# A change to a kernel

A Trainium2 kernel in raw Bass. Each change is traced through the code before it is run; then its result is given, and at the end why.

## The inputs

From the reference program:

~~~python
D_MODEL = 1024
BATCH = 1
SEQ = 256
DEPTH = 2
N_MIXERS = 2
HEAD_DIM = 64
N_HEADS = D_MODEL // HEAD_DIM
ATTN_WIDTH = N_HEADS * HEAD_DIM
ROPE_THETA = 10000.0
NORM_EPS = 1e-6
NSA_KV_HEADS = 2
NSA_GROUP = N_HEADS // NSA_KV_HEADS
NSA_KV_WIDTH = NSA_KV_HEADS * HEAD_DIM
NSA_BRANCHES = 3
CMP_LEN = 32
CMP_STRIDE = 16
CMP_HIDDEN = 256
SLC_LEN = 64
SLC_TOP = 16
WIN_LEN = 512
NSA_IN = ATTN_WIDTH + 6 * NSA_KV_WIDTH + ATTN_WIDTH + NSA_BRANCHES * N_HEADS
SLC_Q_BLOCK = 32
WIN_Q_BLOCK = 128
DIL_PATTERNS = ((128, 1), (512, 4), (2048, 16))
DIL_GROUP_HEADS = (N_HEADS - 2 * (N_HEADS // 3), N_HEADS // 3, N_HEADS // 3)
DIL_IN = 4 * ATTN_WIDTH
DIL_Q_BLOCK = 32
DEPTH_2 = 1
CONV_A_WIDTH = 512
CONV_A_K = 3
DN_HEADS = 8
DN_DK = 128
DN_DV = 128
DN_CONV_K = 5
CHUNK = 64
DN_QK = DN_HEADS * DN_DK
DN_VW = DN_HEADS * DN_DV
N_BRANCH = 2
D_FF = 2816
N_MOD = 9
EPS = 1e-6
IN_COLS = sum(SPLIT_SIZES)
SPLIT_OFFSETS = tuple(int(v) for v in np.cumsum(SPLIT_SIZES)[:-1])
def setup_inputs(seed=0):
    out = dict(first_inputs(seed))
    for name, value in second_inputs(seed + 1).items():
        if name != "x":
            out[name + "_2"] = value
    return out
def setup_inputs(seed=0):
    import zlib
    import numpy as np
    out = dict(_drawn_inputs(seed))
    spreads = {}
    factors = {'norm_g': 3.882,
     'ada_b': 3.415,
     'nsa_pe_k': 8.0,
     'nsa_pe_v': 7.076,
     'nsa_ck_w1': 3.04,
     'nsa_ck_w2': 2.987,
     'norm_ffn1_2': 5.51,
     'norm_mix_2': 2.919,
     'a_log_fwd_2': 2.958,
     'dn_norm_2': 63.535,
     'norm_ffn2_2': 21.918,
     'norm_final_2': 8.697}
    for name, (base, spread) in spreads.items():
        noise = np.random.default_rng([zlib.crc32(name.encode()), seed]).standard_normal(out[name].shape)
        drawn = base * np.exp(spread * noise) if base else spread * noise
        out[name] = jnp.asarray(drawn.astype(out[name].dtype))
    for name, factor in factors.items():
        out[name] = (out[name] * factor).astype(out[name].dtype)
    return out
~~~

## The kernel

This version passes the check below. Parts that the changes do not touch are left out, as marked.

~~~python
from contextlib import ExitStack
import numpy as np
import concourse.bass as bass
from concourse import mybir
P = 128
T = 256
TT = T // P
D = 1024
KC = D // P
NH, DH = 16, 64
G, HG = 2, 8
SCALE = DH ** -0.5
CMP_LEN, CMP_STRIDE, CMP_HIDDEN = 32, 16, 256
NCMP = (T - CMP_LEN) // CMP_STRIDE + 1
# ... lines 15 to 17 left out
DN_HEADS, DN_D = 8, 128
CONV_A = 512
EPS = 1e-6
# ... lines 21 to 27 left out
CHUNKS = 2
UNIT = 512 * CHUNKS
RING = 6
SPLIT = 4
# ... lines 32 to 35 left out
NORMED = (("dil", 0), ("ffn1_up", 0), ("qkv", 0), ("ffn2_up", 0))
BESIDE = (("nsa", 4), ("nsa", 5), ("dil", 6), ("dil", 7))
# ... lines 38 to 43 left out
    parts, where, at = [], {}, 0
# ... lines 45 to 91 left out
        self.outputs = {}
        self.freers = []
        self.pair, self.prev, last = [], [], {}
# ... lines 95 to 146 left out
        pair = 3 if key in BESIDE else (1 + sum(p < 2 for p in self.pair)) % 2
# ... lines 148 to 150 left out
        last[pair] = len(self.freers) - 1
    def free_count(self, eng, tt, o):
        return sum(eng in f[tt] for f in self.freers[:o + 1])
# ... lines 154 to 157 left out
        dmas, at = [], 0
# ... lines 159 to 163 left out
ARENA = 21392
# ... lines 165 to 253 left out
class Chain:
    def __init__(self, eng, sem):
        self.eng, self.sem, self.n = eng, sem, 0
# ... lines 257 to 264 left out
def build(nc, A, const_ap, out, last_block=2):
    ctx = ExitStack()
    with ctx:
# ... lines 268 to 272 left out
        def C(name):
            a, b = CONST_AT[name]
            return const[:, a:b]
        ident, ones = C("ident"), C("ones")
# ... lines 277 to 281 left out
        rows = sb("rows", [P, 3, P])
# ... lines 283 to 297 left out
        w_parts = sb("w_parts", [P, 2 * SPLIT * UNIT], F32R)
        w_hi = w_parts[:, 0:SPLIT * UNIT].rearrange("p (s n) -> p s n", s=SPLIT)
        w_lo = w_parts[:, SPLIT * UNIT:].rearrange("p (s n) -> p s n", s=SPLIT)
        lane_mem = nc.alloc_sbuf_tensor_at("lane_mem", [P, 2 * SPLIT * UNIT], F32, offset=parts_at)
        up_hi = nc.alloc_sbuf_tensor_at("up_hi", [P, FC, T], F32R, offset=arena_at + 4 * UP_AT)
        up_lo = nc.alloc_sbuf_tensor_at("up_lo", [P, FC, T], F32R, offset=arena_at + 4 * (UP_AT + FC * T))
        bank = [ctx.enter_context(nc.psum_tensor(f"bank{i}", [P, 512], F32))[:, :] for i in range(8)]
        class Space:
            def __init__(self, at=0, memory=None, end=ARENA):
                self.at, self.memory, self.end = at, arena if memory is None else memory, end
            def take(self, *shape):
                n = 1
                for s in shape:
                    n *= s
                assert self.at + n <= self.end, (self.at, n)
                view = self.memory[:, self.at:self.at + n]
                self.at += n
                names = "abcd"[:len(shape)]
                if len(shape) > 1:
                    view = view.rearrange(f"p ({' '.join(names)}) -> p {' '.join(names)}",
                                          **dict(zip(names, shape)))
                return view
# ... lines 320 to 324 left out
        parts_used = sem("parts_used")
# ... lines 326 to 329 left out
        bank_free = {(e, t): sem(f"bank_free_{e}{t}") for e in ("dve", "act") for t in range(TT)}
# ... lines 331 to 346 left out
        half_squared, squared = sem("half_squared"), sem("squared")
# ... lines 348 to 351 left out
        squares = sem("squares")
# ... lines 353 to 359 left out
        plan = Plan(stages)
# ... lines 361 to 372 left out
        stream_end = {"dve": None, "act": None, "pool": None}
# ... lines 374 to 376 left out
        def stream_to(who, last):
            eng = ENG[who]
            if stream_end[who] is not None:
                last = min(last, stream_end[who])
            while streamed[who] <= last:
                u = streamed[who]
                streamed[who] += 1
                dmas, consumer, v = plan.units[u]
                if consumer == "split":
                    n = dmas[0][1] * dmas[0][2]
                    raw, hi, lo = ring[:, u % RING, 0:n], w_hi[:, v % SPLIT, 0:n], w_lo[:, v % SPLIT, 0:n]
                    if who == "act":
                        await_unit(eng, u)
                        if v >= SPLIT:
                            eng.wait_ge(hi_used, v - SPLIT + 1)
                            e, ordinal = plan.rest_of[plan.split_units[v - SPLIT]]
                            eng.wait_ge(lo_ready[e], ordinal + 1)
                        eng.copy(hi, raw).then_inc(hi_ready, 1)
                    elif who == plan.rest_of[u][0]:
                        eng.wait_ge(hi_ready, v + 1)
                        if v >= SPLIT:
                            eng.wait_ge(parts_used, v - SPLIT + 1)
                        eng.tensor_tensor(lo, raw, hi.bitcast(F32), ALU.subtract).then_inc(lo_ready[who], 1)
                elif consumer == "ada" and who == "dve":
                    n = plan.ada_at[u]
                    part = plan.outputs["ada", n][1].index(u)
                    if part == 0 and n >= SUMS:
                        ada_collect_up_to(n)
                    for kk in range(CHUNKS * part, CHUNKS * (part + 1)):
                        ada_step(n, kk)
# ... lines 407 to 508 left out
        def await_turns_read(eng, name, banks):
# ... lines 510 to 512 left out
            for e in ("dve", "act"):
                last = [b for b in banks if turn_reader(name, b) == e]
# ... lines 515 to 540 left out
        def ada_beside(n0, i):
            n, kk = n0 + i // 8, i % 8
# ... lines 543 to 567 left out
        def ada_direct(pe, n, first, last):
            acc = bank[n][:, 0:16]
            for i, u in enumerate(plan.outputs["ada", n][1]):
# ... lines 571 to 573 left out
                for c in range(4):
                    for k in range(CHUNKS):
                        kk = CHUNKS * i + k
# ... lines 577 to 586 left out
        def ada_collect(n):
# ... lines 588 to 590 left out
            layer, part = n // 6, n % 6
# ... lines 592 to 630 left out
        def norm0_pe(pe, banks=range(4)):
# ... lines 632 to 653 left out
        RESIDUALS = ("nsa_out", "dil_out", "ffn1_down", "mix_out", "ffn2_down")
        A_HALF, B_HALF = slice(0, 512), slice(512, D)
        def stat_at(layer, field, tt, gained=False):
# ... lines 657 to 695 left out
        def square(act, layer, tt, half, gained=False):
            src = (GAINS[layer][2] if gained else x)[:, tt, half]
            field = 0 if half is A_HALF else 1
            return act.activation(xn[:, 1, B_HALF if gained else A_HALF], src, ACT.Square, scale=D ** -0.5,
                                  accum_out=stat_at(layer, field, tt, gained))
# ... lines 701 to 775 left out
        def norm_dve(dve, layer, link):
            last, first = plan.outputs[RESIDUALS[layer], 1][1], plan.outputs[NORMED[layer]][1]
# ... lines 778 to 789 left out
        def norm_act(act, layer):
            last, first = plan.outputs[RESIDUALS[layer], 1][1], plan.outputs[NORMED[layer]][1]
# ... lines 792 to 808 left out
        def into_norm(pe, layer, left, ready, kc_total=KC):
            last = gemm_steps(pe, RESIDUALS[layer], 1, left, ready, 512, kc_total, by_tile=4)
            first = gemm_steps(pe, *NORMED[layer], from_lhs, f"norm{layer + 1}", 512, by_tile=4, hi_first=True)
# ... lines 812 to 834 left out
        def turned_left_act(act, name, banks, pair=None):
            for b in banks:
                await_turn(act, name, b)
                left_round(act, turn_bank(name, b), (pair or lhs_pair)(b)[0])
        def turned_left_dve(dve, name, banks, pair=None):
            for b in banks:
                await_turn(dve, name, b)
                left_rest(dve, name, b, turn_bank(name, b), pair or lhs_pair)
# ... lines 843 to 863 left out
        blocks = nsa.take(2, CMP_LEN // 2, G, NCMP)
# ... lines 865 to 875 left out
        class Attention:
            def __init__(self, name, space, probsT, items):
                self.name, self.items, n = name, items, len(items)
                self.steps, self.groups = n // 2, n // HP
                self.masked = space.take(2, 3 * P)
                self.probs = space.take(2, 3 * P)
                self.probsT = probsT
                self.top = space.take(n, TT)
                self.bias = space.take(n, TT)
                self.den = space.take(n, TT)
                self.rden = space.take(self.groups, TT, HP)
                self.weight = space.take(self.groups, TT, HP)
                assert space.at <= nsa_rope_end
                self.scored = sem(name + "_scored")
                self.masked_done = sem(name + "_masked")
                self.bias_ready = sem(name + "_bias_ready")
                self.exp_done = sem(name + "_exp_done")
                self.probs_turned = sem(name + "_probs_turned")
                self.probsT_ready = [sem(name + "_probsT_act"), sem(name + "_probsT_dve")]
                self.pv_done = sem(name + "_pv_done")
                self.pv_read = sem(name + "_pv_read")
# ... lines 897 to 915 left out
            def scores(self, pe, p):
                pair = [self.items[2 * p + i] for i in range(2)]
# ... lines 918 to 961 left out
            def mask(self, dve, i):
                mask, m, s = self.items[i][2], self.masked[:, i % 2, :], bank[i % 2]
# ... lines 964 to 985 left out
            def exps(self, act, i):
# ... lines 987 to 989 left out
                act.activation(pr[:, 0:P], m[:, 0:P], ACT.Exp, bias=self.bias[:, i, 0:1], scale=SCALE,
                               accum_out=self.den[:, i, 0:1])
# ... lines 992 to 1053 left out
        def nsa_dve(dve, link):
# ... lines 1055 to 1112 left out
            for tt in range(TT):
                mask = C("mask_cmp").rearrange("p (t n) -> p t n", t=TT)[:, tt:tt + 1, :]
# ... lines 1115 to 1166 left out
            last = nsa_att.groups - 1
# ... lines 1168 to 1235 left out
        def await_z(dve, stage, half):
# ... lines 1237 to 1239 left out
            for tt in range(TT):
                last = [key for key in BESIDE if key[0] == stage][-1]
                dve.wait_ge(bank_free["act", tt], plan.free_count("act", tt, plan.outputs[last][0]))
        def silu_z(act, stage, z):
            first, second = [(s, j) for s, j in BESIDE if s == stage]
# ... lines 1245 to 1540 left out
        mix = Space(0)
        qkT = mix.take(2 * DN_HEADS, T)
        under_z = Space(mix.at)
        z_gain = mix.take(TT, D)
        sig = mix.take(TT, 2, D)
        beta = mix.take(TT, 2 * DN_HEADS)
        beta_k = mix.take(TT, 2 * DN_HEADS)
# ... lines 1548 to 1556 left out
        g_rows = mix.take(T)
# ... lines 1558 to 1561 left out
        y_ss, y_ms, y_r = [mix.take(DN_HEADS, TT) for _ in range(3)]
# ... lines 1563 to 1580 left out
        y_b = qkT[:, 0:DN_HEADS, :].rearrange("p h (t d) -> p t h d", t=TT)
# ... lines 1582 to 1624 left out
        def mix_dve(dve, link):
# ... lines 1626 to 1679 left out
            for tt in range(TT):
                near, far = slice(8 * tt, 8 * tt + 8), slice(8 - 8 * tt, 16 - 8 * tt)
# ... lines 1682 to 1728 left out
                    dve.tensor_tensor(s, s, gemm_bank("a_out", j, tt)[:, :], ALU.mult).then_inc(bank_free["dve", tt], 1)
            delta_dve(dve, link)
            b_units, m_units = plan.outputs["b_out", 0][1], plan.outputs["mix_out", 0][1]
# ... lines 1732 to 1738 left out
                    await_tile(dve, "b_out", j, tt)
                    s = sig[:, tt, 1, 512 * j:512 * (j + 1)]
                    dve.tensor_tensor(s, s, gemm_bank("b_out", j, tt)[:, :], ALU.mult).then_inc(bank_free["dve", tt], 1)
# ... lines 1742 to 1750 left out
        def mix_act(act):
# ... lines 1752 to 1777 left out
            for tt in range(TT):
                await_output(act, "ca", 0, tt)
                act.copy(ca_b[:, tt, :], gemm_bank("ca", 0, tt)[:, :]).then_inc(bank_free["act", tt], 1)
# ... lines 1781 to 1784 left out
            for tt in range(TT):
                await_output(act, "ca", 1, tt)
                act.copy(ca_c[:, tt, :], gemm_bank("ca", 1, tt)[:, :]).then_inc(bank_free["act", tt], 1)
            stream_ahead("act", "ca", 2)
            for p in range(8):
# ... lines 1790 to 1792 left out
                act.activation(sq[:, p % 2, :, :], qkT[:, 2 * p:2 * p + 2, :], ACT.Square).then_inc(sq_ready, 1)
# ... lines 1794 to 1798 left out
            for tt in range(TT):
                await_output(act, "z", 0, tt)
                act.activation(z_gain[:, tt, 0:512], gemm_bank("z", 0, tt)[:, :], ACT.Silu).then_inc(bank_free["act", tt], 1)
# ... lines 1802 to 1806 left out
            for tt in range(TT):
                await_output(act, "z", 1, tt)
                act.activation(z_gain[:, tt, 512:1024], gemm_bank("z", 1, tt)[:, :], ACT.Silu).then_inc(bank_free["act", tt], 1)
            sig_all = sig.rearrange("p t g d -> p t (g d)")
            for j in range(4):
                at = GATE_W * (j + 1) - 32
                for tt in range(TT):
                    await_output(act, "gate", j, tt)
                    act.activation(sig_all[:, tt, at:at + GATE_W], gemm_bank("gate", j, tt)[:, 0:GATE_W],
                                   ACT.Sigmoid).then_inc(bank_free["act", tt], 1)
            stream_ahead("act", "a_out", 1)
            delta_act(act)
            b_units, m_units = plan.outputs["b_out", 0][1], plan.outputs["mix_out", 0][1]
            stream_to("act", b_units[2])
            act.wait_ge(d["y"], 2 * DN_HEADS)
# ... lines 1822 to 1827 left out
        def mix_pool(pool):
# ... lines 1829 to 1836 left out
            pool.tensor_tensor(k_len.rearrange("p t h -> p (t h)"), qk_sum[:, 1, :, :].rearrange("p t h -> p (t h)"),
                               C("half").broadcast_to([P, n]), ALU.pow).then_inc(k_len_ready, 1)
            pool.wait_ge(k_len_ready, 2)
            pool.tensor_tensor(qs, qs, C("minus_half").broadcast_to([P, n]), ALU.pow).then_inc(k_len_ready, 1)
            o = plan.outputs["z", 1][0]
            for tt in range(TT):
                pool.wait_ge(bank_free["act", tt], plan.free_count("act", tt, o))
# ... lines 1844 to 1847 left out
            for j in range(2):
                for tt in range(TT):
                    o = plan.outputs["b_out", j][0]
                    pool.wait_ge(bank_free["dve", tt], plan.free_count("dve", tt, o))
# ... lines 1852 to 1855 left out
        def mix_pe(pe):
            def qkv_turns(j):
                o = plan.outputs["qkv", j][0]
                for tt in range(TT):
                    pe.wait_ge(bank_free["act", tt], plan.free_count("act", tt, o))
# ... lines 1861 to 1874 left out
            for tt in range(TT):
                for i, m in ((0, "cum_fwd"), (1, "cum_bwd")):
                    pe.matmul(bank[6][:, tt * 16 + i * 8:tt * 16 + i * 8 + 8], C(m), g_log[:, tt, i * 8:i * 8 + 8],
                              start=True, stop=True)
            pe.matmul(bank[6][:, 32:40], C("after"), g_log[:, 0, 0:8], start=True, stop=True)
            pe.matmul(bank[6][:, 40:48], C("before"), g_log[:, 1, 8:16], start=True, stop=True).then_inc(g_summed, 1)
# ... lines 1881 to 1889 left out
            for tt in range(TT):
                pe.wait_ge(bank_free["dve", tt], plan.free_count("dve", tt, o))
# ... lines 1892 to 1895 left out
            for tt in range(TT):
                mm = pe.transpose(bank[7][:, T + tt * 16:T + tt * 16 + 16], qk_rows[0:16, tt * P:(tt + 1) * P],
                                  ident[0:16, 0:16])
# ... lines 1899 to 1909 left out
            turn(pe, "grow", 0, [(g_cum[:, tt, :], P, 16, tt * P) for tt in range(TT)])
            gemm(pe, "z", 1, from_lhs, "norm3", 512)
            ada_sum(pe, 25)
            for j in range(4):
# ... lines 1914 to 1919 stand in the diff
            pe.wait_ge(d["y"], DN_HEADS)
            pe.wait_ge(d["u_far"], 2 * ROUNDS)
            turn_tokens(pe, "y_b", lambda tt, c: y_b[:, tt, c, :], [0])
            pe.wait_ge(d["o_scaled"], 2 * ROUNDS)
            turn_tokens(pe, "y_b", lambda tt, c: y_b[:, tt, c, :], [1])
            steps = gemm_steps(pe, "b_out", 0, from_lhs, "y_b", 512)
            for _ in range(24):
                next(steps)
            pe.wait_ge(d["y"], 2 * DN_HEADS)
            turn_tokens(pe, "y_b", lambda tt, c: y_b[:, tt, c, :], (2, 3))
            for _ in steps:
                pass
            steps = gemm_steps(pe, "b_out", 1, from_lhs, "y_b", 512)
# ... lines 1933 to 1945 left out
            into_norm(pe, 3, from_lhs, "merged")
        LV = N_LEVELS - 1
        ROUNDS = DN_HEADS // 4
# ... lines 1949 to 1956 stand in the diff
                self.u_near, self.u_far = under.take(2, TT, P), under.take(2, TT, P)
                self.mix = space.take(2, 2, 3, P)
                self.far = space.take(2, 2, P)
                at = space.at
                self.coupling = space.take(2, 2 * TT, P)
                under = Space(at, space.memory, space.at)
                self.rhs = under.take(2, TT, P)
                self.blocks = space.take(8, HALF)
# ... lines 1965 to 1977 stand in the diff
        d = {n: sem("delta_" + n) for n in d_names}
        def head(r, n, a=0):
            return 4 * r + 2 * n + a
        def at_head(r, n, a):
            return 4 * r + 2 * a + n + 1
        def at_lane(r, n):
            return 2 * r + n + 1
# ... lines 1985 to 1988 left out
        def rows_bank(L, a):
            return L.bank[3 - a]
        def in_halves(pe, out, left, right):
            for m in range(8):
                for half in (TOP, BOTTOM):
# ... lines 1994 to 2031 stand in the diff
                for s in range(1, LV + 1):
                    for n, L in enumerate(lanes):
                        pe.wait_ge(d["level"], masked_level(r, n, s))
                        if s == 1:
                            pe.wait_ge(d["first_x"], at_lane(r, n))
                        else:
                            pe.wait_ge(d["x_updated"], at_level(r, n, s - 1))
                        in_halves(pe, L.bank[0], L.level[:, s % 2, :, :],
                                  lambda half, m: L.X[half, m, :]).then_inc(d["lx"], 1)
                    for n, L in enumerate(lanes):
                        if s == 1:
                            pe.wait_ge(d["mixed"], at_head(r, n, 1))
# ... lines 2044 to 2048 left out
                for n, L in enumerate(lanes):
                    pe.wait_ge(d["x_updated"], at_level(r, n, LV))
                    for a in range(2):
                        for tt in range(TT):
                            c = (2 * a + tt) * HALF
                            pe.matmul(L.bank[0][BOTTOM, c:c + HALF], L.coupling[TOP, a, tt, BOTTOM],
                                      L.X[TOP, 4 * a + tt, :], start=True, stop=True)
                            mm = pe.matmul(L.bank[0][TOP, c:c + HALF], L.coupling[BOTTOM, a, 2 + tt, TOP],
                                           L.X[BOTTOM, 4 * a + 2 + tt, :], start=True, stop=True)
                    mm.then_inc(d["lx6"], 1)
                for n, L in enumerate(lanes):
                    pe.wait_ge(d["lx6_copied"], at_lane(r, n))
# ... lines 2061 to 2069 left out
                for n, L in enumerate(lanes):
                    pe.wait_ge(d["inverse"], at_lane(r, n))
                    for a in range(2):
                        for tt in range(TT):
                            c = (2 * a + tt) * P
                            mm = pe.matmul(L.bank[2][:, c:c + P], L.inverse[:, a, 3 * tt, :], v_hat[:, tt, head(r, n, a), :],
                                           start=True, stop=True)
                    mm.then_inc(d["z_near"], 1)
                for n, L in enumerate(lanes):
                    pe.wait_ge(d["u_near"], at_lane(r, n))
                    for a in range(2):
                        for dr in range(2):
                            c = (2 * a + 1 - dr) * P
                            mm = pe.matmul(L.bank[3][:, c:c + P], L.far[:, a, dr, :], L.u_near[:, a, dr, :],
                                           start=True, stop=True)
                    mm.then_inc(d["w"], 1)
                for n, L in enumerate(lanes):
                    pe.wait_ge(d["rhs"], at_lane(r, n))
# ... lines 2088 to 2093 left out
                for n, L in enumerate(lanes):
                    pe.wait_ge(d["u_far"], at_lane(r, n))
                    for a in range(2):
                        near, far = L.u_near[:, a, :, :], L.u_far[:, a, :, :]
                        for tt, terms in enumerate((((0, 0, near[:, 0, :]), (1, 2, near[:, 1, :]), (1, 0, far[:, 0, :])),
                                                    ((1, 1, near[:, 1, :]), (0, 2, near[:, 0, :]), (0, 1, far[:, 1, :])))):
                            c = (2 * a + tt) * P
                            for i, (dr, blk, u) in enumerate(terms):
# ... lines 2102 to 2107 stand in the diff
        def in_four(b):
            return b.rearrange("p (a t i) -> p a t i", a=2, t=TT)
        def flat(x):
            return x.rearrange("p m i -> p (m i)")
        def delta_dve(dve, link):
# ... lines 2113 to 2159 stand in the diff
                        if s > 1:
                            dve.wait_ge(d["x_updated"], at_level(r, n, s - 1))
                        dve.tensor_tensor(flat(L.X), flat(L.X), L.bank[1][:, :], ALU.subtract).then_inc(d["x_updated"], 1)
                        dve.wait_ge(d["y_stepped"], at_level(r, n, s))
                        if s == 1:
                            dve.wait_ge(d["first"], at_lane(r, n))
# ... lines 2166 to 2169 left out
                        else:
                            inverse = L.inverse.rearrange("p a m i -> p (a m) i")
                            dve.memset(L.inverse[TOP, :, 2:4, BOTTOM], 0.0)
                            dve.memset(L.inverse[BOTTOM, :, 0:2, TOP], 0.0)
                            for half in (TOP, BOTTOM):
# ... lines 2175 to 2180 stand in the diff
                for n, L in enumerate(lanes):
                    h = head(r, n)
                    dve.wait_ge(d["w"], at_lane(r, n))
                    dve.tensor_tensor(L.rhs, v_hat[:, :, h:h + 2, :].rearrange("p t a i -> p a t i"), in_four(L.bank[3]),
                                      ALU.subtract).then_inc(d["rhs"], 1)
                for n, L in enumerate(lanes):
                    dve.wait_ge(d["z_far"], at_lane(r, n))
                    dve.tensor_tensor(L.u_far, in_four(L.bank[0]), per_head(beta_far, r, n), ALU.mult).then_inc(d["u_far"], 1)
# ... lines 2189 to 2212 stand in the diff
                for n, a in ORDER:
                    L = lanes[n]
                    act.wait_ge(d["shifted"], at_head(r, n, a))
                    for dr in range(2):
                        c = dr * DN_HEADS + head(r, n, a)
                        for tt in range(TT):
                            act.activation(L.decay[:, a, dr, tt, :], L.decay[:, a, dr, tt, :], ACT.Exp,
                                           bias=g_in[:, tt, c:c + 1])
                        at = dr * T + (1 - dr) * P
                        ins = act.activation(L.decay[:, a, dr, 2, :], rows_bank(L, a)[:, at:at + P],
                                             ACT.Exp, bias=g_off[:, c:c + 1])
                    ins.then_inc(d["decay"], 1)
                for n, L in enumerate(lanes):
                    act.wait_ge(d["system"], at_head(r, n, 1))
                    coupling = L.coupling.rearrange("p a m i -> p (a m) i")
                    for half in (TOP, BOTTOM):
                        ins = act.copy(L.blocks[half, :, :], coupling[half, :, half])
                    ins.then_inc(d["blocks"], 1)
                for n, L in enumerate(lanes):
                    act.wait_ge(d["first_turned"], at_lane(r, n))
                    act.copy(flat(L.X), L.bank[0][:, :]).then_inc(d["first_x"], 1)
                for s in range(1, LV + 1):
# ... lines 2235 to 2240 stand in the diff
                for n, L in enumerate(lanes):
                    act.wait_ge(d["corner"], at_lane(r, n))
# ... lines 2243 to 2262 stand in the diff
                    for n, L in enumerate(lanes):
                        if s == 0:
                            pool.wait_ge(d["blocks"], at_lane(r, n))
                        if s == 2:
                            pool.wait_ge(d["first"], at_lane(r, n))
                        if s > 2:
                            pool.wait_ge(d["lx"], at_level(r, n, s - 2))
# ... lines 2270 to 2278 stand in the diff
        def second_dve(dve, link):
            ffn_dve(dve, "ffn1", 2, range(17, 24))
            norm_dve(dve, 2, link)
            mix_dve(dve, link)
# ... lines 2283 to 2321 left out
        def final_act(act):
            _, _, result = GAINS[4]
            last = plan.outputs["ffn2_down", 1][1]
# ... lines 2325 to 2353 left out
        def _(act):
            at = 0
            for ap, n in param_rows(A):
                act.dma_start(rows[at:at + n, 0, :], ap).then_inc(params_in, 16)
                at += n
            act.dma_start(rows[0:120, 1, :], A["conv_dn_2"][0].rearrange("k (r c) -> (k r) c", c=P)).then_inc(params_in, 16)
            act.dma_start(rows[0:24, 2, :], A["ada_b"][0].rearrange("(r c) -> r c", c=P)).then_inc(params_in, 16)
            act.dma_start(rows[24:48, 2, :], A["ada_b"][1].rearrange("(r c) -> r c", c=P)).then_inc(params_in, 16)
            act.dma_start(rows[48:120, 2, :], A["b_ada_2"][0].rearrange("(r c) -> r c", c=P)).then_inc(params_in, 16)
# ... lines 2363 to 2408 left out
        def _(pe):
# ... lines 2410 to 2412 left out
            pe.transpose(bank[7][:, 2 * P:2 * P + 120], rows[0:120, 2, :], ident[0:120, 0:120]).then_inc(cols_done, 1)
# ... lines 2414 to 2462 left out
~~~

## The check

Each version is built for the chip and then run in the instruction-level simulator with its race detector on. The run must end, and the outputs must be finite and agree with the reference within bounds. A version can fail by a data race, a semaphore race, a deadlock, NaN or inf, wrong values, a read of memory that it has not written, or a refusal by the build. The simulator fills memory that was never written with NaN and refuses most reads of bytes that still belong to an earlier tile.

## Change 1, to the kernel above

~~~diff
--- before.py
+++ after.py
@@ -1914,6 +1914,8 @@
                 gemm(pe, "gate", j, from_lhs, "norm3", GATE_W)
                 ada_sum(pe, 26 + j)
             for j in range(2):
+                if j:
+                    delta_ahead_pe(pe)
                 gemm(pe, "a_out", j, lambda k, tt: [y[:, k, tt * P:(tt + 1) * P] for y in (y_a_hi, y_a_lo)], "y_a", 512,
                      kc_total=CONV_A // P)
             delta_pe(pe)
@@ -1949,8 +1951,8 @@
         ORDER = ((0, 0), (1, 0), (0, 1), (1, 1))
         TOP, BOTTOM = slice(0, HALF), slice(HALF, P)
         class Lane:
-            def __init__(self, n, space):
-                self.bank = bank[4 * n:4 * n + 4]
+            def __init__(self, banks, space):
+                self.bank = banks
                 at = space.at
                 self.decay = space.take(2, 2, 3, P)
                 under = Space(at, space.memory, space.at)
@@ -1965,13 +1967,18 @@
                 at = space.at
                 self.level = space.take(2, 8, HALF)
                 self.inverse = Space(at, space.memory, space.at).take(2, 2 * TT, P)
-                under = Space(at, space.memory, space.at)
-                self.o, self.squares = under.take(2, TT, P), under.take(2, TT, P)
                 self.X, self.Y = space.take(8, HALF), space.take(8, HALF)
                 self.LX = space.take(8, HALF)
                 self.LX6 = self.LX[:, 0:2 * TT, :]
-        lanes = [Lane(0, Space(0, lane_mem[:, :], 2 * SPLIT * UNIT)), Lane(1, Space(mix.at))]
-        d_names = ["rows", "shifted", "decay", "products", "system", "mixed", "blocks", "level", "first", "first_turned",
+        spare = 2 * plan.pair[plan.outputs["a_out", 0][0]]
+        last = 2 * plan.pair[plan.outputs["a_out", 1][0]]
+        lane_space = Space(mix.at)
+        lanes = [Lane(bank[4:8], Space(0, lane_mem[:, :], 2 * SPLIT * UNIT)),
+                 Lane([bank[last], bank[last + 1], bank[spare], bank[spare + 1]], lane_space)]
+        for L in lanes:
+            L.o = lane_space.take(2, TT, P)
+        squared_scratch = lane_space.take(8, P)
+        d_names = ["rows", "shifted", "decay", "keys", "queries", "system", "mixed", "blocks", "level", "first", "first_turned",
                    "first_x", "lx", "lx_copied", "x_stepped", "y_stepped", "x_updated", "y_updated", "lx6", "lx6_copied",
                    "corner", "inverse", "z_near", "u_near", "w", "rhs", "z_far", "u_far", "o", "o_scaled",
                    "squared", "mean", "rms", "y"]
@@ -1994,38 +2001,53 @@
                     mm = pe.matmul(out[half, m * HALF:(m + 1) * HALF], left[half, m, :], right(half, m),
                                    start=True, stop=True)
             return mm
-        def delta_pe(pe):
-            for tt in range(TT):
-                for e in ("dve", "act"):
-                    pe.wait_ge(bank_free[e, tt], plan.free_count(e, tt, plan.outputs["a_out", 1][0]))
+        def head_rows_pe(pe, r, n, a):
+            for dr in range(2):
+                c = dr * DN_HEADS + head(r, n, a)
+                mm = pe.matmul(rows_bank(lanes[n], a)[:, dr * T:(dr + 1) * T], ident[0:16, c:c + 1].broadcast_to([16, P]),
+                               g_rows[0:16, :], start=True, stop=True)
+            mm.then_inc(d["rows"], 1)
+        def pairs_pe(pe, r, n, a, on, name):
+            h = head(r, n, a)
+            kT = qkT[:, DN_HEADS + h, :]
+            right = kT if name == "keys" else qkT[:, h, :]
+            for i, (jt, it) in enumerate(((0, 0), (1, 1), (0, 1), (1, 0))):
+                mm = pe.matmul(lanes[n].bank[on][:, i * P:(i + 1) * P], kT[:, jt * P:(jt + 1) * P],
+                               right[:, it * P:(it + 1) * P], start=True, stop=True)
+            mm.then_inc(d[name], 1)
+        def keys_pe(pe, r, n, a):
+            if a:
+                pe.wait_ge(d["system"], at_head(r, n, 0))
+            pairs_pe(pe, r, n, a, 0, "keys")
+        def queries_pe(pe, r, n, a):
+            if a:
+                pe.wait_ge(d["mixed"], at_head(r, n, 0))
+            elif r:
+                pe.wait_ge(d["o_scaled"], at_lane(r - 1, n))
+            pairs_pe(pe, r, n, a, 1, "queries")
+        def delta_ahead_pe(pe):
             await_turns_read(pe, "grow", [0])
             await_turns_read(pe, "v", range(4))
             pe.wait_ge(mod_ready, 30)
+            keys_pe(pe, 0, 0, 0)
+            queries_pe(pe, 0, 0, 0)
+            o = plan.outputs["a_out", 0][0]
+            for tt in range(TT):
+                for e in ("dve", "act"):
+                    pe.wait_ge(bank_free[e, tt], plan.free_count(e, tt, o))
+            for n, a in ORDER:
+                head_rows_pe(pe, 0, n, a)
+        def delta_pe(pe):
+            for tt in range(TT):
+                for e in ("dve", "act"):
+                    pe.wait_ge(bank_free[e, tt], plan.free_count(e, tt, plan.outputs["a_out", 1][0]))
+            keys_pe(pe, 0, 1, 0)
+            queries_pe(pe, 0, 1, 0)
             for r in range(ROUNDS):
-                for n, a in ORDER:
-                    L = lanes[n]
-                    if r and a == 0:
-                        pe.wait_ge(d["o_scaled"], at_lane(r - 1, n))
-                    for dr in range(2):
-                        c = dr * DN_HEADS + head(r, n, a)
-                        mm = pe.matmul(rows_bank(L, a)[:, dr * T:(dr + 1) * T], ident[0:16, c:c + 1].broadcast_to([16, P]),
-                                       g_rows[0:16, :], start=True, stop=True)
-                    mm.then_inc(d["rows"], 1)
-                for n, a in ORDER:
-                    L, h = lanes[n], head(r, n, a)
-                    kT, qT = qkT[:, DN_HEADS + h, :], qkT[:, h, :]
-                    pairs = ((0, 0), (1, 1), (0, 1), (1, 0))
-                    if a:
-                        pe.wait_ge(d["system"], at_head(r, n, 0))
-                    for i, (jt, it) in enumerate(pairs):
-                        pe.matmul(L.bank[0][:, i * P:(i + 1) * P], kT[:, jt * P:(jt + 1) * P], kT[:, it * P:(it + 1) * P],
-                                  start=True, stop=True)
-                    if a:
-                        pe.wait_ge(d["mixed"], at_head(r, n, 0))
-                    for i, (jt, it) in enumerate(pairs):
-                        mm = pe.matmul(L.bank[1][:, i * P:(i + 1) * P], kT[:, jt * P:(jt + 1) * P],
-                                       qT[:, it * P:(it + 1) * P], start=True, stop=True)
-                    mm.then_inc(d["products"], 1)
+                for n in range(2):
+                    keys_pe(pe, r, n, 1)
+                for n in range(2):
+                    queries_pe(pe, r, n, 1)
                 for n, L in enumerate(lanes):
                     pe.wait_ge(d["first"], at_lane(r, n))
                     in_halves(pe, L.bank[0], L.Y, lambda half, m: ident[half, half]).then_inc(d["first_turned"], 1)
@@ -2102,6 +2124,16 @@
                                 mm = pe.matmul(L.bank[1][:, c:c + P], L.mix[:, a, dr, blk, :], u,
                                                start=(i == 0), stop=(i == 2))
                     mm.then_inc(d["o"], 1)
+                    if r + 1 < ROUNDS:
+                        if n == 0:
+                            head_rows_pe(pe, r + 1, 0, 0)
+                        else:
+                            for at in ORDER[1:]:
+                                head_rows_pe(pe, r + 1, *at)
+                        keys_pe(pe, r + 1, n, 0)
+                if r + 1 < ROUNDS:
+                    for n in range(2):
+                        queries_pe(pe, r + 1, n, 0)
         def per_head(row, r, n):
             h = head(r, n)
             return row[:, :, h:h + 2].rearrange("p t (a o) -> p a t o", o=1).broadcast_to([P, 2, TT, P])
@@ -2113,47 +2145,61 @@
             link.wait()
             dve.wait_ge(z_gained, 2)
             dve.wait_ge(k_len_ready, 3)
+            def shifted(r, n, a):
+                L = lanes[n]
+                dve.wait_ge(d["rows"], at_head(r, n, a))
+                for dr, name in enumerate(("incl_fwd", "incl_bwd")):
+                    mask = C(name).rearrange("p (o i) -> p o i", o=1).broadcast_to([P, TT, P])
+                    ins = dve.tensor_tensor(L.decay[:, a, dr, 0:TT, :],
+                                            rows_bank(L, a)[:, dr * T:(dr + 1) * T].rearrange("p (t i) -> p t i", t=TT),
+                                            mask, ALU.add)
+                ins.then_inc(d["shifted"], 1)
+            def system(r, n, a):
+                L, h = lanes[n], head(r, n, a)
+                kk = L.bank[0]
+                dve.wait_ge(d["decay"], at_head(r, n, a))
+                dve.wait_ge(d["keys"], at_head(r, n, a))
+                for dr in range(2):
+                    for tt in range(TT):
+                        bk = beta_k[:, tt, dr * DN_HEADS + h:dr * DN_HEADS + h + 1]
+                        dve.scalar_tensor_tensor(L.coupling[:, a, 2 * dr + tt, :], kk[:, tt * P:(tt + 1) * P], bk,
+                                                 L.decay[:, a, dr, tt, :], ALU.mult, ALU.mult)
+                dve.tensor_tensor(L.far[:, a, :, :], kk[:, 2 * P:4 * P].rearrange("p (b i) -> p b i", b=2),
+                                  L.decay[:, a, :, 2, :], ALU.mult).then_inc(d["system"], 1)
+            def mixed(r, n, a):
+                L, kq = lanes[n], lanes[n].bank[1]
+                dve.wait_ge(d["queries"], at_head(r, n, a))
+                dve.tensor_tensor(L.mix[:, a, 0, :, :], kq[:, 0:3 * P].rearrange("p (b i) -> p b i", b=3),
+                                  L.decay[:, a, 0, :, :], ALU.mult)
+                dve.tensor_tensor(L.mix[:, a, 1, 0:2, :], kq[:, 0:2 * P].rearrange("p (b i) -> p b i", b=2),
+                                  L.decay[:, a, 1, 0:2, :], ALU.mult)
+                dve.tensor_tensor(L.mix[:, a, 1, 2, :], kq[:, 3 * P:4 * P], L.decay[:, a, 1, 2, :],
+                                  ALU.mult).then_inc(d["mixed"], 1)
+            def mean(r, n):
+                h = head(r, n)
+                dve.wait_ge(d["squared"], at_lane(r, n))
+                dve.tensor_scalar(y_ms[:, h:h + 2, :], y_ss[:, h:h + 2, :], 1.0 / DN_D, EPS, ALU.mult,
+                                  ALU.add).then_inc(d["mean"], 1)
+            def normed(r, n):
+                dve.wait_ge(d["rms"], at_lane(r, n))
+                for a in range(2):
+                    h = head(r, n, a)
+                    for tt in range(TT):
+                        dve.scalar_tensor_tensor(y_b[:, tt, h, :], lanes[n].o[:, a, tt, :], y_r[:, h, tt:tt + 1],
+                                                 z_gain[:, tt, h * P:(h + 1) * P], ALU.mult, ALU.mult).then_inc(d["y"], 1)
+            for n, a in ORDER:
+                shifted(0, n, a)
             for r in range(ROUNDS):
                 for n, a in ORDER:
-                    L = lanes[n]
-                    dve.wait_ge(d["rows"], at_head(r, n, a))
-                    for dr, name in enumerate(("incl_fwd", "incl_bwd")):
-                        mask = C(name).rearrange("p (o i) -> p o i", o=1).broadcast_to([P, TT, P])
-                        ins = dve.tensor_tensor(L.decay[:, a, dr, 0:TT, :],
-                                                rows_bank(L, a)[:, dr * T:(dr + 1) * T].rearrange("p (t i) -> p t i", t=TT),
-                                                mask, ALU.add)
-                    ins.then_inc(d["shifted"], 1)
-                def system(n, a):
-                    L, h = lanes[n], head(r, n, a)
-                    kk = L.bank[0]
-                    dve.wait_ge(d["decay"], at_head(r, n, a))
-                    dve.wait_ge(d["products"], at_head(r, n, a))
-                    if r:
-                        dve.wait_ge(d["y"], 8 * (r - 1) + 4 * (n + 1))
-                    for dr in range(2):
-                        for tt in range(TT):
-                            bk = beta_k[:, tt, dr * DN_HEADS + h:dr * DN_HEADS + h + 1]
-                            dve.scalar_tensor_tensor(L.coupling[:, a, 2 * dr + tt, :], kk[:, tt * P:(tt + 1) * P], bk,
-                                                     L.decay[:, a, dr, tt, :], ALU.mult, ALU.mult)
-                    dve.tensor_tensor(L.far[:, a, :, :], kk[:, 2 * P:4 * P].rearrange("p (b i) -> p b i", b=2),
-                                      L.decay[:, a, :, 2, :], ALU.mult).then_inc(d["system"], 1)
-                def mixed(n, a):
-                    L, kq = lanes[n], lanes[n].bank[1]
-                    dve.tensor_tensor(L.mix[:, a, 0, :, :], kq[:, 0:3 * P].rearrange("p (b i) -> p b i", b=3),
-                                      L.decay[:, a, 0, :, :], ALU.mult)
-                    dve.tensor_tensor(L.mix[:, a, 1, 0:2, :], kq[:, 0:2 * P].rearrange("p (b i) -> p b i", b=2),
-                                      L.decay[:, a, 1, 0:2, :], ALU.mult)
-                    dve.tensor_tensor(L.mix[:, a, 1, 2, :], kq[:, 3 * P:4 * P], L.decay[:, a, 1, 2, :],
-                                      ALU.mult).then_inc(d["mixed"], 1)
-                for a in range(2):
-                    for n in range(2):
-                        system(n, a)
-                    for n in range(2):
-                        mixed(n, a)
+                    system(r, n, a)
+                for n in range(2):
+                    mixed(r, n, 0)
                 for n, L in enumerate(lanes):
                     dve.wait_ge(d["level"], masked_level(r, n, 0))
                     dve.tensor_tensor(L.Y, C("ident_half").rearrange("p (o i) -> p o i", o=1).broadcast_to([P, 8, HALF]),
                                       L.level[:, 0, :, :], ALU.subtract).then_inc(d["first"], 1)
+                for n in range(2):
+                    mixed(r, n, 1)
                 for s in range(1, LV + 1):
                     for n, L in enumerate(lanes):
                         dve.wait_ge(d["x_stepped"], at_level(r, n, s))
@@ -2175,6 +2221,13 @@
                                 ins = dve.tensor_tensor(inverse[half, :, half], L.Y[half, :, :],
                                                         L.bank[2][half, :].rearrange("p (m i) -> p m i", m=8), ALU.subtract)
                             ins.then_inc(d["y_updated"], 1)
+                    if r and s == 3:
+                        mean(r - 1, 0)
+                    if r and s == 4:
+                        normed(r - 1, 0)
+                        mean(r - 1, 1)
+                    if r and s == 5:
+                        normed(r - 1, 1)
                 for n, L in enumerate(lanes):
                     dve.wait_ge(d["z_near"], at_lane(r, n))
                     dve.tensor_tensor(L.u_near, in_four(L.bank[2]), per_head(beta_near, r, n), ALU.mult).then_inc(d["u_near"], 1)
@@ -2189,24 +2242,25 @@
                 for n, L in enumerate(lanes):
                     dve.wait_ge(d["o"], at_lane(r, n))
                     dve.tensor_tensor(L.o, in_four(L.bank[1]), per_head(q_scale, r, n), ALU.mult).then_inc(d["o_scaled"], 1)
-                for n, L in enumerate(lanes):
-                    h = head(r, n)
-                    if (r, n) == (ROUNDS - 1, 1):
-                        stream_end["dve"] = None
-                        stream_to("dve", plan.outputs["b_out", 0][1][0])
-                    dve.wait_ge(d["squared"], at_lane(r, n))
-                    dve.tensor_scalar(y_ms[:, h:h + 2, :], y_ss[:, h:h + 2, :], 1.0 / DN_D, EPS, ALU.mult,
-                                      ALU.add).then_inc(d["mean"], 1)
-                for n, L in enumerate(lanes):
-                    dve.wait_ge(d["rms"], at_lane(r, n))
-                    if (r, n) == (ROUNDS - 1, 1):
-                        turned_left_dve(dve, "y_b", (0, 1))
-                    for a in range(2):
-                        h = head(r, n, a)
-                        for tt in range(TT):
-                            dve.scalar_tensor_tensor(y_b[:, tt, h, :], L.o[:, a, tt, :], y_r[:, h, tt:tt + 1],
-                                                     z_gain[:, tt, h * P:(h + 1) * P], ALU.mult, ALU.mult).then_inc(d["y"], 1)
+                    if r + 1 < ROUNDS:
+                        for at in ORDER[1:] if n else ORDER[:1]:
+                            shifted(r + 1, *at)
+            r = ROUNDS - 1
+            mean(r, 0)
+            stream_end["dve"] = None
+            stream_to("dve", plan.outputs["b_out", 0][1][0])
+            mean(r, 1)
+            normed(r, 0)
+            turned_left_dve(dve, "y_b", (0, 1))
+            normed(r, 1)
         def delta_act(act):
+            def square_part(r, i):
+                n, a, tt = i // 4, i // 2 % 2, i % 2
+                L, h = lanes[n], head(r, n, a)
+                act.wait_ge(d["o_scaled"], at_lane(r, n))
+                ins = act.activation(squared_scratch[:, i, :], L.o[:, a, tt, :], ACT.Square, accum_out=y_ss[:, h, tt:tt + 1])
+                if i % 4 == 3:
+                    ins.then_inc(d["squared"], 1)
             b_units = plan.outputs["b_out", 0][1]
             stream_end["act"] = None
             for r in range(ROUNDS):
@@ -2235,6 +2289,8 @@
                     for n, L in enumerate(lanes):
                         act.wait_ge(d["lx"], at_level(r, n, s))
                         act.copy(flat(L.LX), L.bank[0][:, :]).then_inc(d["lx_copied"], 1)
+                        if r and s < 5:
+                            square_part(r - 1, 2 * s - 2 + n)
                 for n, L in enumerate(lanes):
                     act.wait_ge(d["lx6"], at_lane(r, n))
                     act.copy(flat(L.LX6), L.bank[0][:, 0:T]).then_inc(d["lx6_copied"], 1)
@@ -2243,20 +2299,13 @@
                     corner = L.bank[1][:, 0:T].rearrange("p (a t i) -> p a t i", a=2, t=TT)
                     act.mul(L.inverse[TOP, :, 0:2, BOTTOM], corner[TOP, :, :, :], -1.0)
                     act.mul(L.inverse[BOTTOM, :, 2:4, TOP], corner[BOTTOM, :, :, :], -1.0).then_inc(d["inverse"], 1)
-                for n, L in enumerate(lanes):
-                    act.wait_ge(d["o_scaled"], at_lane(r, n))
-                    for a in range(2):
-                        h = head(r, n, a)
-                        for tt in range(TT):
-                            ins = act.activation(L.squares[:, a, tt, :], L.o[:, a, tt, :], ACT.Square,
-                                                 accum_out=y_ss[:, h, tt:tt + 1])
-                    ins.then_inc(d["squared"], 1)
-                    if r == ROUNDS - 1:
-                        if n == 0:
-                            stream_to("act", b_units[0])
-                        else:
-                            turned_left_act(act, "y_b", (0, 1))
-                            stream_to("act", b_units[1])
+            for n in range(2):
+                for part in range(4):
+                    square_part(ROUNDS - 1, 4 * n + part)
+                if n == 0:
+                    stream_to("act", b_units[0])
+            turned_left_act(act, "y_b", (0, 1))
+            stream_to("act", b_units[1])
         def delta_pool(pool):
             for r in range(ROUNDS):
                 for s in range(LV + 1):
@@ -2270,9 +2319,9 @@
                         pool.tensor_tensor(L.level[:, s % 2, :, :], L.blocks,
                                            C(f"level_{s}").rearrange("p (o i) -> p o i", o=1).broadcast_to([P, 8, HALF]),
                                            ALU.mult).then_inc(d["level"], 1)
-                for n in range(2):
-                    h = head(r, n)
-                    pool.wait_ge(d["mean"], at_lane(r, n))
+                for q, n in ([(r - 1, 0), (r - 1, 1)] if r else []) + ([(r, 0), (r, 1)] if r == ROUNDS - 1 else []):
+                    h = head(q, n)
+                    pool.wait_ge(d["mean"], at_lane(q, n))
                     pool.tensor_tensor(y_r[:, h:h + 2, :], y_ms[:, h:h + 2, :],
                                        C("minus_half").rearrange("p (o i) -> p o i", o=1).broadcast_to([P, 2, TT]),
                                        ALU.pow).then_inc(d["rms"], 1)
~~~

### Trace

1. The hunks in order.
 - mix_pe: `delta_ahead_pe(pe)` runs between the `a_out` 0 and `a_out` 1 gemms.
 - Lane: it takes a list of banks, and `o` and `squares` no longer lie under `level`.
 - Lanes: lane 0 gets banks 4..7 with `lane_mem`; lane 1 gets the two `a_out` pairs, with `o` for both lanes and `squared_scratch` after it in the arena. `products` becomes `keys` and `queries`.
 - PE: rows, keys and queries become helpers, and part of round r+1 is issued inside round r.
 - DVE: `shifted` moves early, `mixed(r, n, 1)` moves after `first`, and `mean` and `normed` of round r-1 move into levels 3..5 of round r. The wait on `d["y"]` in `system` goes.
 - ACT: squares go in eight parts. Pool: the pow for round r-1 comes after the levels of round r.

2. Banks. `pair = 3 if key in BESIDE else (1 + sum(p < 2 ...)) % 2` alternates 0 and 1, so consecutive `a_out` outputs take different pairs. `spare` and `last` are therefore 0 and 2 in some order, and lane 1 owns banks 0..3. Does early work touch the pair that gemm `a_out` 1 is writing? `rows_bank` is `L.bank[3 - a]`: banks 7 and 6 for lane 0, `spare+1` and `spare` for lane 1. The rows are issued after the `free_count` wait for `a_out` 0 on both engines. The last pair first gets `keys_pe(pe, 0, 1, 0)`, after the `a_out` 1 free wait. Disjoint.

3. Banks 4 and 5 get lane 0's first keys and queries, after the waits on turns "grow" and "v" and on `mod_ready` 30. Could `mod_ready` 30 now block on something that needs `a_out` 1? PE has already issued `ada_sum` 26..29 in the gate loop. On DVE, `delta_dve` follows the `a_out` multiply directly, so no collect sits between them; the collecting line is left out, and no printed line makes it depend on `a_out` 1.

4. Lane 0's SBUF is `lane_mem`, over `w_parts`, which gemm `a_out` 1 reads. `rows` now reaches 4 before that gemm. Does `shifted(0, 0, 0)` overwrite live weights? DVE reaches it only after multiplying both `a_out` 1 tiles, each awaited from PE, and the Trainium skill's TensorE page says matmuls complete in program order. ACT writes decay only after `shifted`. The early rows release nothing else.

5. Semaphore numbers. `at_head` = 4r+2a+n+1. Rows rise in the order (0,0), (1,0), (0,1), (1,1) = 1..4; in round 1, (0,0) gives 5 and `ORDER[1:]` gives 6, 7, 8. Keys: 1 ahead, 2 in `delta_pe`, 3 and 4 in the loop; 5 and 6 after round 0's `o`; 7 and 8 in round 1. Queries match. `system` follows ORDER, and `mixed` goes n=0,1 for a=0, then for a=1. Every wait names its own increment.

6. Transition from round 0 to round 1. `head_rows_pe(1,0,0)` writes bank[3], whose `w` DVE read for `rhs`; PE waited `rhs` for both lanes before z_far. Rows for a=1 write bank[2], read for `u_near`, also waited. `keys_pe(1, n, 0)` writes bank[0] after this iteration's `u_far` wait for lane n. Queries write bank[1] after `o_scaled` at_lane(0, n). Each overwritten bank has its reader finished.

7. SBUF aliases. `u_near` and `u_far` lie under `decay`, and `o` matmuls read them. Does `shifted(1, 0, 0)` come too soon? It waits rows 5, which PE increments after lane 0's `o` matmuls. Lane 1's rows follow lane 1's `o`. `coupling` shares space with `rhs`; `system` of round 1 waits keys, issued after `u_far`, hence after z_far read `rhs`. `mix` is rewritten after queries, which follow `o_scaled`.

8. The removed `d["y"]` wait protected `o` under `level` and `inverse`. `o` now has its own space, so Pool's new levels cannot touch it. `o_scaled(1, n)` overwrites `o` behind its wait for `d["o"]`, which PE raises after waiting for `u_far` of round 1, a DVE increment later than `normed(0, n)`, and ACT's reads finished before `mean`, through `squared`.

9. Round 1 cross-engine order, with LV = 5 as the name `lx6` fits (`N_LEVELS` is left out). ACT does `square_part(0, 2*s - 2 + n)` for s=1..4: parts 0..7. Part 3 raises `squared` to 1 at s=2, part 7 to 2 at s=4. DVE's `mean(0,0)` at s=3 waits 1. Pool finishes level 5 once `lx` of level 3 is done, then waits `mean` 1 and raises `rms`. Nothing that Pool needs to raise `rms` 1 is behind DVE's `normed(0,0)` at s=4. `mean(0,1)` waits 2, met by ACT at s=4; `normed(0,1)` at s=5 waits `rms` 2. There is no cycle.

10. `y_b` is a view of `qkT[:, 0:8]`. `normed(0, n)` writes heads 0..3 during round 1, whose queries read heads 4..7; round 0's were consumed. `y` reaches 8 there and 16 at the end, so `pe.wait_ge(d["y"], DN_HEADS)` still means heads 0..3.

11. The head moves: PE waits `first` only after queries a=1, which wait `mixed` a=0, issued by DVE before its `level` wait. `mixed(r, n, 1)` comes after `first`; PE's x step waits `mixed` at_head(r, n, 1). No cycle, and bank 1 is not overwritten early.

12. The tail. ACT splits `b_units[0]` into `w_parts` after lane 0's squares, hence after `o_scaled` 3, when lane 0's last matmul has finished. DVE writes the low part after `hi_ready`, before `normed(1, 0)`; lane 0's `o` is in the arena, so it survives. PE turns "y_b" [0] after `u_far` 4 and [1] after `o_scaled` 4, which free bank[0] and bank[1] of both lanes. `turned_left_dve` needs only `y` 8, met in round 1.

13. Space. Lane 0 takes 1536+1536+512+1024+512+1024+1024+512 = 7680 of 8192 words. The arena side grows by 512+512+1024 = 2048 words. The total of `mix` cannot be formed from the printed lines; the arena limit of 21392 remains a risk, since `take` asserts it.

14. Weighing. No race, cycle or stale read followed from the printed lines. The riskiest new access is `shifted(1, n, a)` over `u_near`, closed by `rows` rising only after that lane's `o` matmuls. The arena sum is the main unsettled point. The forecast is that it passes.

Verdict before the run: it passes the check (chance of passing: 76 in 100).

### Result

The version passed the check.

## Why change 1 passed

A near version failed with a data race:

~~~text
RaceCondition: Single-core race (core 0)
WRITE(w_parts) without proper synchronization with prior op READ(lane_mem_49) which is DVE instruction #1293, but this WRITE is only synchronized with DVE instructions through #1292.
[cut]
~~~

From that version to this one:

~~~diff
--- before.py
+++ after.py
@@ -1971,5 +1971,4 @@
                 self.LX = space.take(8, HALF)
                 self.LX6 = self.LX[:, 0:2 * TT, :]
-                self.o = space.take(2, TT, P)
         spare = 2 * plan.pair[plan.outputs["a_out", 0][0]]
         last = 2 * plan.pair[plan.outputs["a_out", 1][0]]
@@ -1977,4 +1976,6 @@
         lanes = [Lane(bank[4:8], Space(0, lane_mem[:, :], 2 * SPLIT * UNIT)),
                  Lane([bank[last], bank[last + 1], bank[spare], bank[spare + 1]], lane_space)]
+        for L in lanes:
+            L.o = lane_space.take(2, TT, P)
         squared_scratch = lane_space.take(8, P)
         d_names = ["rows", "shifted", "decay", "keys", "queries", "system", "mixed", "blocks", "level", "first", "first_turned",
~~~

The easiest place to break is the tail, where `w_parts` streaming resumes while the last `normed` still reads `o`. `lane_mem` lies over `w_parts`, so whatever lane 0 keeps there must be dead before the split units are written again. No printed split write waits for `d["y"]`: ACT runs `stream_to("act", b_units[0])` after the squares, and `stream_to` waits only on the unit and on semaphores such as `hi_ready`, `hi_used` and `parts_used`.

The line that keeps this right is `L.o = lane_space.take(2, TT, P)`, which puts both lanes' `o` in the arena. Lane 0 then ends at word 7680 of 8192.

The near version had `self.o = space.take(2, TT, P)`. That put lane 0's `o` at words 7680 to 8191, inside slot 3 of `w_lo` (which starts at 4096 + 3 × 1024 = 7168). Its message names a `WRITE(w_parts)` not ordered after a DVE `READ(lane_mem_49)`, #1293. That read is likely one of `normed`'s reads of `lanes[0].o`, and the write likely a low part. The message does not name the writing engine, and `plan.rest_of` is not printed.

The rule comes from the code's aliasing and from the message: a buffer laid over reused memory needs its last reader ordered before the next writer.

On a chip. No chip run of this version is shown, and a pass in the simulator leaves that open.

The trace in hindsight. Step 12 decided it: "lane 0's `o` is in the arena, so it survives" is what the near run confirms. One phrase there is false: "`turned_left_dve` needs only `y` 8". It takes banks (0, 1), whose turns on PE also wait for `d["u_far"]` 4 and `d["o_scaled"]` 4; both are raised earlier on DVE, so no cycle follows. Recounted and right: growth of 2048, `at_head`, square parts 3 and 7.

Resting on left-out lines: `mod_ready` 30 in step 3, LV = 5 in step 9, and "DVE writes the low part" in step 12, since `plan.rest_of` is not printed. The pass settles step 13's doubt about the arena total, and that `mod_ready` 30 does not block.

To carry over. When a change makes a buffer live longer and that buffer lies over weight-streaming memory, compute its word range against the stream's slots and find what orders its last read before the next streamed write.
